# A change to a kernel

A Trainium2 kernel in raw Bass. Each change is traced through the code before it is run; then its result is given, and at the end why.

## The inputs

From the reference program:

~~~python
D_MODEL = 1024
BATCH = 1
SEQ = 256
DEPTH = 2
N_A_LAYERS = DEPTH // 2
N_B_LAYERS = DEPTH - N_A_LAYERS
POOL_WINDOWS = (2, 4, 8, 16)
N_POOL_GROUPS = len(POOL_WINDOWS)
POOL_GROUP = D_MODEL // N_POOL_GROUPS
N_HEADS = 16
QK_NOPE_DIM = 128
QK_ROPE_DIM = 64
QK_DIM = QK_NOPE_DIM + QK_ROPE_DIM
V_DIM = 128
Q_LORA_RANK = 256
KV_LORA_RANK = 128
ROPE_THETA = 10000.0
Q_BLOCK = 128
D_FF = 2816
RMS_EPS = 1e-6
N_EVEN = (DEPTH + 1) // 2
N_ODD = DEPTH // 2
N_NORMS = 6
D_FF_2 = ((8 * D_MODEL // 3 + 127) // 128) * 128
FFN_RES = 0.5
SB_HEADS = 8
SB_HEAD_DIM = 64
SB_WIDTH = SB_HEADS * SB_HEAD_DIM
SB_BLOCK = 128
CONV_CH = D_MODEL // 2
CONV_WIDTH = 31
EVEN_IN = 3 * SB_WIDTH + 2 * CONV_CH
EVEN_OUT = SB_WIDTH + CONV_CH
GLA_HEADS = 4
GLA_KEY = D_MODEL // 2
GLA_VAL = D_MODEL
GLA_DK = GLA_KEY // GLA_HEADS
GLA_DV = GLA_VAL // GLA_HEADS
GATE_RANK = 16
GATE_TAU = 16.0
GLA_CHUNK = 64
ODD_IN = 2 * GLA_KEY + 2 * GLA_VAL + GATE_RANK
NORM_EPS = 1e-6
def setup_inputs(seed=0):
    out = dict(first_inputs(seed))
    for name, value in second_inputs(seed + 1).items():
        if name != "x":
            out[name + "_2"] = value
    return out
def setup_inputs(seed=0):
    import zlib
    import numpy as np
    out = dict(_drawn_inputs(seed))
    spreads = {}
    factors = {'ffn_pre_norm': 2.786,
     'ffn_post_norm': 3.488,
     'kv_in_norm': 7.073,
     'ckv_norm': 7.119,
     'q_lora_norm': 8.0,
     'conv_ln_b_2': 3.471,
     'gla_b_gate_2': 8.0}
    for name, (base, spread) in spreads.items():
        noise = np.random.default_rng([zlib.crc32(name.encode()), seed]).standard_normal(out[name].shape)
        drawn = base * np.exp(spread * noise) if base else spread * noise
        out[name] = __import__('jax').numpy.asarray(drawn.astype(out[name].dtype))
    for name, factor in factors.items():
        out[name] = (out[name] * factor).astype(out[name].dtype)
    return out
~~~

## The kernel

This version passes the check below. Parts that the changes do not touch are left out, as marked.

~~~python
import concourse.bass as bass
from concourse import mybir
from contextlib import ExitStack
P = 128
TOKENS, D, F = 256, 1024, 2816
TT = TOKENS // P
KD = D // P
NF = F // P
HEADS, ROPE, NOPE = 16, 64, 128
GROUP = 4
SB_PAIRS = 4
CONV_W, CONV_TILES = 31, 4
PE_TAPS = (0, 3, 3, 3)
POOL_REACH = 2 * P
GLA_HEADS, GLA_DV = 4, 256
LEVELS = 7
EPS = 1e-6
# ... lines 18 to 23 left out
COL = {name: KD * i for i, name in enumerate(PRE_GAINS)}
# ... lines 25 to 30 left out
ROW_USERS = ("pool", "final", "ffn4", "hyb", "ffn5", "ffn6", "gla", "ffn7")
def stage_plan(stages):
    plan, at = [], dict(a=0, b=0, update=0, norm=0, square=0, xt=0, ffn=0, row=0, y=0, scaled=0, deferred=0, turned=0)
    for kind, i in stages:
# ... lines 35 to 48 stand in the diff
        rooted = 0 if kind == "mla" else pre
        mid = {"kv": 2, "mla": 2, "hyb": 2, "gla": 8}.get(kind, 0)
        if kind == "mla":
# ... lines 52 to 58 stand in the diff
        at["b"] += B_TILES.get(kind, 0)
        at["norm"] += rooted + mid + (2 if second else 0)
        at["square"] = s["square_post"] + (4 if second else 0)
        at["xt"] += kind != "final" and not reuse
        at["turned"] += kind != "final" and not reuse
        at["ffn"] += kind == "ffn"
        at["row"] += name in ROW_USERS
        at["update"] += kind != "kv"
        at["y"] += kind not in ("kv", "final")
        at["scaled"] += kind != "final" and not reuse and not raw
        at["deferred"] += late
    return plan, at
def build(nc, wa, wb, x, cols_in, rows_in, ident_in, trig_in, pool_in, penal_in, sb_in, gla_in, gate_in, taps_in,
# ... lines 72 to 74 left out
    plan, total = stage_plan(stages)
    NA, NB, NORMS = total["a"], total["b"], total["norm"] + 2
    kinds = [s["kind"] for s in plan]
    ctx = ExitStack()
    with ctx:
        def sb(name, shape, dt=f32):
            return ctx.enter_context(nc.sbuf_tensor(name, shape, dt))
        def sem(name):
            return ctx.enter_context(nc.semaphore(name))
        rawA = [sb(f"rawA{i}", [P, 2048]) for i in range(2)]
        rawB = [sb(f"rawB{i}", [P, 1024]) for i in range(2)]
        hiA = [sb(f"hiA{i}", [P, 2048], f32r) for i in range(2)]
        loA = [sb(f"loA{i}", [P, 2048], f32r) for i in range(2)]
# ... lines 88 to 90 left out
        xs = sb("xs", [P, TT, D])
        ms = sb("ms", [P, NORMS, 2])
        ms_eps = sb("ms_eps", [P, NORMS])
        rstd = sb("rstd", [P, NORMS])
        minus_half = sb("minus_half", [P, 1])
        act_warm = sb("act_warm", [P, 16])
        xh = sb("xh", [P, KD, TOKENS], f32r)
        xl = sb("xl", [P, KD, TOKENS], f32r)
        flag = sb("flag", [P, 2])
        half_line = sb("half_line", [P, 8])
        act_s = sb("act_s", [P, 2, TOKENS])
        act_h = sb("act_h", [P, 2, TOKENS])
# ... lines 103 to 106 left out
        ident = sb("ident", [P, P])
# ... lines 108 to 112 left out
        k_rope = sb("k_rope", [P, 2, TOKENS])
# ... lines 114 to 120 left out
        X = ctx.enter_context(nc.psum_tensor("X", [P, 4, 512], f32))
        Y = ctx.enter_context(nc.psum_tensor("Y", [P, 4, 512], f32))
# ... lines 123 to 152 left out
        root = arena[:, 12000:12000 + TOKENS]
# ... lines 154 to 161 left out
        kv_rot = rg.take(2, TOKENS)
# ... lines 163 to 219 left out
        a_hi, a_lo, a_free = sem("a_hi"), sem("a_lo"), sem("a_free")
# ... lines 221 to 224 left out
        phase_loaded = {k: sem(f"{k}_loaded") for k in ("pool", "mla", "hyb", "gla")}
# ... lines 226 to 228 left out
        ms_done, eps_done, rstd_done = sem("ms_done"), sem("eps_done"), sem("rstd_done")
        ln_eps = sem("ln_eps")
        sum_eps = sem("sum_eps")
        diag_done, xt_psum, xh_done, xl_done = sem("diag_done"), sem("xt_psum"), sem("xh_done"), sem("xl_done")
        oh_done, ol_done = sem("oh_done"), sem("ol_done")
        y_part, h_done = sem("y_part"), sem("h_done")
        root_psum, root_done, gate_scaled, up_scaled = (sem(n) for n in ("root_psum", "root_done", "gate_scaled", "up_scaled"))
        vec_chain = sem("vec_chain")
        gate_psum, up_psum, silu_done = sem("gate_psum"), sem("up_psum"), sem("silu_done")
        prod_done, prod_hi, prod_lo = sem("prod_done"), sem("prod_hi"), sem("prod_lo")
        out_done = sem("out_done")
# ... lines 240 to 245 stand in the diff
        mproj_psum, mproj_free = sem("mproj_psum"), [sem("mproj_free0"), sem("mproj_free1")]
        mscore_psum, mmax_done, mexp_done, mp_done = (sem(n) for n in ("mscore_psum", "mmax_done", "mexp_done", "mp_done"))
        mp_t, mpt_done, mo_psum, mo_hi, mo_lo = (sem(n) for n in ("mp_t", "mpt_done", "mo_psum", "mo_hi", "mo_lo"))
        sg_psum, ssig_done, sgated, conv_done = (sem(n) for n in ("sg_psum", "ssig_done", "sgated", "conv_done"))
# ... lines 250 to 271 left out
        def head_gain(k):
            at = COL["gla_ng"] + k % 2
# ... lines 274 to 286 left out
        def bank_view(tile, *dims):
            names = "abcd"[:len(dims)]
            spec = "p (" + " ".join(names) + ") -> p " + " ".join(names)
            return tile[:, :].rearrange(spec, **dict(zip(names, dims)))
        def wait_y(engine, s, t, half=1):
            engine.wait_ge(y_part, 4 * s["y"] + 2 * t + half + 1)
        def wait_h(engine, s, t, half=1):
            if s["update"] == 0:
                engine.wait_ge(x_loaded[t], 16)
            else:
                place = 2 * half + t if s["crossed"] else 2 * t + half
                engine.wait_ge(h_done, 4 * (s["update"] - 1) + place + 1)
# ... lines 299 to 353 left out
        def _(pool):
            nc.gpsimd.memset(minus_half[:, :], -0.5).then_inc(half_set, 1)
            nc.gpsimd.memset(flag[:, 0:1], 0.0).then_inc(a_free, 2)
# ... lines 357 to 368 left out
            for s in plan:
                def power(n):
                    nc.gpsimd.tensor_tensor(rstd[:, n:n + 1], ms_eps[:, n:n + 1], minus_half[:, :],
                                            ALU.pow).then_inc(rstd_done, 1)
# ... lines 373 to 377 left out
                def sum_power(n, square):
                    sums_taken[0] += 1
                    pool.wait_ge(ms_done, square)
                    nc.gpsimd.tensor_scalar(ms_eps[:, n:n + 1], ms[:, n, 0:1], ms[:, n, 1:2], EPS, ALU.add, ALU.add
                                            ).then_inc(sum_eps, 1)
# ... lines 383 to 389 stand in the diff
                    if s["kind"] == "pool" or s["raw"]:
                        sum_power(s["norm"] + 1, s["square"] + 4)
                    else:
                        powers(s["norm"] + 1, s["norm"] + 2)
# ... lines 394 to 399 left out
                if s["a"] == 0 and "pool" in kinds:
                    n = plan[1]["a"]
                    gain = row_gain[0].rearrange("p (g r c) -> p g r c", g=4, r=1).broadcast_to([P, 4, 2, 256])
                    raw = rawA[n % 2].rearrange("p (g r c) -> p g r c", g=4, r=2)
                    pool.wait_ge(row_loaded[0], 16)
                    pool.wait_ge(a_loaded[n % 2], loads(n, n % 2))
                    nc.gpsimd.tensor_tensor(raw, raw, gain, ALU.mult).then_inc(pool_weighted, 1)
                while pending:
                    load_row(pending.pop())
                for k in before_mixer:
# ... lines 410 to 412 left out
                    if k == "mla":
                        pool.dma_start(trig, trig_in).then_inc(phase_loaded[k], 16)
                        pool.dma_start(mask_r[:, :], penal_in).then_inc(phase_loaded[k], 16)
                        nc.gpsimd.tensor_copy(ident_r[:, :], ident[:, :]).then_inc(m_set, 1)
                        nc.gpsimd.memset(k_rope.rearrange("p a b -> p (a b)"), 0.0).then_inc(m_set, 1)
# ... lines 418 to 428 left out
                if s["kind"] == "kv":
                    n = s["norm_mid"]
                    pool.wait_ge(kv_eps, 1)
                    nc.gpsimd.tensor_tensor(rstd[:, n:n + TT], ms_eps[:, n:n + TT],
                                            minus_half.broadcast_to([P, TT]), ALU.pow).then_inc(rstd_done, TT)
                elif s["kind"] == "hyb":
                    n = s["norm_mid"]
                    pool.wait_ge(ln_eps, 1)
                    nc.gpsimd.tensor_tensor(rstd[:, n:n + TT], ms_eps[:, n:n + TT],
                                            minus_half.broadcast_to([P, TT]), ALU.pow).then_inc(rstd_done, TT)
                elif s["kind"] == "gla":
                    n = s["norm"]
                    pool.wait_ge(rstd_done, n + TT)
# ... lines 442 to 451 left out
                    for lo, hi in ((0, 4), (4, 7), (7, 8)):
                        eps_taken[0] += 1
                        pool.wait_ge(eps_done, eps_taken[0])
                        nc.gpsimd.tensor_tensor(rstd[:, n + lo:n + hi], ms_eps[:, n + lo:n + hi],
                                                minus_half.broadcast_to([P, hi - lo]), ALU.pow
                                                ).then_inc(rstd_done, hi - lo)
# ... lines 458 to 467 left out
        def _(act):
# ... lines 469 to 473 left out
            def split_A(n, p, part=None):
                if isinstance(n, int) and n >= NA:
                    return
                if part != 1 or isinstance(n, int) and n == 0:
                    act.wait_ge(a_loaded[p], loads(n, p))
                    act.wait_ge(a_free, n + 1)
# ... lines 480 to 486 left out
            def head_quarter(q):
# ... lines 488 to 491 left out
                if q == 0:
                    act.wait_ge(a_free, 1)
# ... lines 494 to 496 left out
            def split_B(n, p):
                act.wait_ge(b_loaded[p], loads(n, p))
                act.wait_ge(b_free, n + 1)
                nc.scalar.activation(hiB[p][:, :], rawB[p][:, :], ACT.Copy).then_inc(b_hi, 1)
            def mean_square(n, src, junk, scale, part=0):
                nc.scalar.activation(junk, src, ACT.Square, scale=scale,
                                     accum_out=ms[:, n, part:part + 1]).then_inc(ms_done, 1)
            def norm_in(s):
                if not s["reuse"]:
                    for t in range(TT):
                        for half in range(2):
                            wait_h(act, s, t, half)
                            mean_square(s["norm"] + t, h[:, t, HALF[half]], Y[:, 2 * t + half, :], D ** -0.5, half)
            def raw_squares(s, t):
# ... lines 511 to 516 stand in the diff
                    if k >= 6:
                        act.wait_ge(xl_done, KD * s["xt"] + k - 1)
                    nc.scalar.activation(xh[:, k, :], x_slot(k), ACT.Copy,
                                         scale=cols[:, COL[gain] + k:COL[gain] + k + 1]).then_inc(xh_done, 1)
                    if s["a"] == 0 and k in HEAD_AFTER:
                        head_quarter(HEAD_AFTER.index(k))
            def second_hi(kv, gain, ks):
                for k in ks:
                    act.wait_ge(xl_done, KD * kv["xt"] + (k + 1 if k < 4 else KD))
# ... lines 526 to 529 left out
            def norm_out(s):
                for t in range(TT):
                    for half in range(2):
# ... lines 533 to 535 left out
                        junk = (act_s, act_h)[half].rearrange("p a b -> p (a b)")
                        mean_square(s["norm_post"] + t, Y[:, 2 * t + half, :], junk, D ** -0.5, half)
            def ffn(s):
                a, b, e = s["a"], s["b"], NF * s["ffn"]
                warm(ACT.Silu)
                if a == 0:
# ... lines 542 to 553 stand in the diff
                    xt_hi(s, s["name"])
                if a == 0:
                    split_A(1, 1, 0).then_inc(head_hi, 1)
# ... lines 557 to 586 stand in the diff
                        latent_hi()
                    act.wait_ge(prod_done, e + 1 + f)
                    nc.scalar.activation(act_hh[:, p, :], act_h[:, p, :], ACT.Copy).then_inc(prod_hi, 1)
                    if not first:
                        split_A(a + 2 + f, (a + p) % 2)
                step(0, 0, first=True)
                step(1, 1)
                with act.Fori(1, NF // 2 - 1) as j:
                    step(2 * j, 0)
                    step(2 * j + 1, 1)
                step(NF - 2, 0)
                step(NF - 1, 1, last=True)
                if a == 0:
                    act.wait_ge(const_loaded, 16)
                if s["second"]:
                    norm_out(s)
            def pooling(s):
# ... lines 604 to 615 stand in the diff
            def latent_root():
                act.wait_ge(kv_root, 1)
                nc.scalar.activation(kv_r, Y[:, 1, 0:TOKENS], ACT.Copy).then_inc(kv_root_out, 1)
            def latent_hi():
                act.wait_ge(ckv_normed, 1)
                nc.scalar.activation(ckvh[:, :], kv_n, ACT.Copy).then_inc(ckv_hi, 1)
            def mla(s):
# ... lines 623 to 666 left out
                def copy_pt(i):
# ... lines 668 to 670 left out
                    nc.scalar.activation(m_pt[:, i % 2, :], p_bank(i)[:, 0:384], ACT.Copy).then_inc(mpt_done, 1)
                def out_hi(i):
                    act.wait_ge(mo_psum, i + 1)
                    nc.scalar.activation(oh(i), o_bank(i), ACT.Copy).then_inc(mo_hi, 1)
# ... lines 675 to 697 left out
            def hyb(s):
# ... lines 699 to 710 left out
                def pair_in(p):
                    act.wait_ge(sqk_psum, p + 1)
                    bank = pair_bank(p)
                    for r in range(2):
                        rows = slice(64 * r, 64 * r + 64)
# ... lines 716 to 801 left out
            def gla(s):
# ... lines 803 to 820 left out
                for t in range(TT):
                    act.wait_ge(ggate_psum, t + 1)
                    sl = slice(512 * t, 512 * t + 512)
                    nc.scalar.activation(g_abs[:, sl], Y[:, 1 + t, :], ACT.Abs).then_inc(g_chain, 1)
                for t in range(TT):
                    sl = slice(512 * t, 512 * t + 512)
# ... lines 827 to 829 left out
                for t in range(TT):
                    sl = slice(512 * t, 512 * t + 512)
# ... lines 832 to 880 left out
                    mean_square(s["norm_mid"] + c, y_tile(t)[:, GLA_DV * i:GLA_DV * (i + 1)],
                                act_s[:, c % 2, :], GLA_DV ** -0.5)
# ... lines 883 to 907 left out
        def _(dve):
# ... lines 909 to 937 left out
            def add_eps(n, square, halves=True):
                dve.wait_ge(ms_done, square)
                nc.vector.tensor_scalar(ms_eps[:, n:n + 1], ms[:, n, 0:1], ms[:, n, 1:2] if halves else EPS,
                                        EPS if halves else None, ALU.add, *([ALU.add] if halves else [])
                                        ).then_inc(eps_done, 1)
            def norm_in(s, dst=None, src=None):
                for t in range(TT):
                    n = s["norm"] + t
                    if t and s["kind"] != "pool":
                        add_eps(n, s["square"] + 2 * t + 2)
                    dve.wait_ge(rstd_done, n + 1)
                    nc.vector.tensor_scalar((dst or diag)(t), src(t) if src else ident[:, :], rstd[:, n:n + 1],
                                            None, ALU.mult).then_inc(diag_done, 1)
# ... lines 951 to 970 left out
            def plain(s, factor, t, half):
                cut = HALF[half]
                wait_y(dve, s, t, half)
                nc.vector.scalar_tensor_tensor(h[:, t, cut], Y[:, 2 * t + half, :], factor, h[:, t, cut],
                                               ALU.mult, ALU.add).then_inc(h_done, 1)
            def update(s, factor):
# ... lines 977 to 989 left out
                def add(t, half):
                    cut, n = HALF[half], s["norm_post"] + t
                    dve.wait_ge(vec_chain, chain0 + 2 * t + half + 1)
                    dve.wait_ge(rstd_done, n + 1)
                    nc.vector.scalar_tensor_tensor(h[:, t, cut], xs[:, t, cut], rstd[:, n:n + 1], h[:, t, cut],
                                                   ALU.mult, ALU.add).then_inc(h_done, 1)
# ... lines 996 to 1006 left out
            def ffn(s):
                a, b, e = s["a"], s["b"], NF * s["ffn"]
                halved = s["early"] and not s["ahead"]
# ... lines 1010 to 1014 left out
                    add_eps(s["norm"], s["square"] + 1, halves=False)
# ... lines 1016 to 1018 left out
                    add_eps(s["norm"] + 1, s["square"] + 2, halves=False)
                    dve.wait_ge(a_hi, a + 2)
                    half_A(a + 1, 1, a_lo)
                elif a == 0:
                    dve.wait_ge(head_hi, 4)
                    nc.vector.tensor_tensor(loA[1][:, 0:D], rawA[1][:, 0:D], hiA[1][:, 0:D].bitcast(f32), ALU.subtract
                                            ).then_inc(head_lo, 1)
                    dve.wait_ge(a_hi, 2)
                    nc.vector.tensor_tensor(loA[1][:, D:2 * D], rawA[1][:, D:2 * D],
                                            hiA[1][:, D:2 * D].bitcast(f32), ALU.subtract).then_inc(a_lo, 1)
                else:
# ... lines 1030 to 1036 stand in the diff
                    split_B(b + f, (b + p) % 2)
# ... lines 1038 to 1058 stand in the diff
                                            ALU.subtract).then_inc(prod_lo, 1)
                    if first and s["reuse"]:
                        latent_lo()
                    if not last:
                        split_A(a + 2 + f, (a + p) % 2)
                step(0, 0, first=True)
                step(1, 1)
                with dve.Fori(1, NF // 2 - 1) as j:
# ... lines 1067 to 1077 left out
            def final(s):
                gain = wait_row(s)
                for t in range(TT):
                    n = s["norm"] + t
                    if t:
                        add_eps(n, s["square"] + 2 * t + 2)
                    dve.wait_ge(rstd_done, n + 1)
                    for half in range(2):
                        cut = HALF[half]
                        nc.vector.scalar_tensor_tensor(h[:, t, cut], h[:, t, cut], rstd[:, n:n + 1], gain[:, cut],
                                                       ALU.mult, ALU.mult).then_inc(h_done, 1)
            def rotate(out_ap, straight, swapped, tmp, done):
                chain[0] += 2
                nc.vector.tensor_tensor(tmp[:, 0, :], straight, trig[:, 0, :], ALU.mult).then_inc(vec_chain, 1)
                nc.vector.tensor_tensor(tmp[:, 1, :], swapped, trig[:, 1, :], ALU.mult).then_inc(vec_chain, 1)
# ... lines 1093 to 1099 stand in the diff
                second_lo("ffn2", range(4))
                split_A(s["a"] + 2, (s["a"] + 2) % 2)
                second_lo("ffn2", range(4, KD))
            def latent_keys():
                dve.wait_ge(phase_loaded["mla"], 32)
                dve.wait_ge(kv_psum, 2)
                chain[0] += 2
# ... lines 1107 to 1121 stand in the diff
                                               ALU.mult, ALU.mult).then_inc(ckv_normed, 1)
            def latent_lo():
                dve.wait_ge(ckv_normed, 1)
                dve.wait_ge(ckv_hi, 1)
                nc.vector.tensor_tensor(ckvl[:, :], kv_n, ckvh[:, :].bitcast(f32), ALU.subtract).then_inc(ckv_lo, 1)
            def mla(s):
                a, b = s["a"], s["b"]
                xt_lo(s, "mla")
                split_B(b, b % 2)
                for t in range(TT):
                    token = s["norm"] + t
                    dve.wait_ge(ms_done, s["square"] + 2 * t + 2)
                    link(nc.vector.tensor_scalar(ms_eps[:, token:token + 1], ms[:, token, 0:1], ms[:, token, 1:2], EPS,
                                                 ALU.add, ALU.add))
                for t in range(TT):
                    n, token = s["norm_mid"] + t, s["norm"] + t
                    dve.wait_ge(ms_done, s["square_mid"] + t + 1)
                    nc.vector.scalar_tensor_tensor(ms_eps[:, n:n + 1], ms_eps[:, token:token + 1], EPS, ms[:, n, 0:1],
                                                   ALU.mult, ALU.add).then_inc(eps_done, 1)
                for t in range(TT):
                    n = s["norm_mid"] + t
                    dve.wait_ge(rstd_done, n + 1)
# ... lines 1144 to 1174 left out
                def normalise(i):
                    dve.wait_ge(mexp_done, 2 * i + 2)
                    link(nc.vector.reciprocal(m_rsum[:, i, :], m_sum[:, i, :]))
                    for t in range(TT):
                        c0, c1 = (0, P) if t == 0 else (P, 384)
                        nc.vector.tensor_scalar(m_p[:, i % 2, c0:c1], m_p[:, i % 2, c0:c1], m_rsum[:, i, t:t + 1],
                                                None, ALU.mult).then_inc(mp_done, 1)
# ... lines 1182 to 1212 left out
            def hyb(s):
# ... lines 1214 to 1242 left out
                def gate(c):
# ... lines 1244 to 1318 left out
            def gla(s):
# ... lines 1320 to 1347 left out
                def head_out(c):
                    i, t = GLA_ORDER[c]
                    n = s["norm_mid"] + c
                    sl = slice(GLA_DV * i, GLA_DV * (i + 1))
# ... lines 1352 to 1422 left out
        def _(pe):
            owed = []
# ... lines 1425 to 1428 left out
            def mm(*args, **kw):
                return say(nc.tensor.matmul(*args, **kw))
            def by_weights(out_ap, wh, wl, k, first, last, th=xh, tl=xl):
                mm(out_ap, wh, th[:, k, :], start=first, stop=False)
                mm(out_ap, wh, tl[:, k, :], start=False, stop=False)
                return mm(out_ap, wl, th[:, k, :], start=False, stop=last)
# ... lines 1435 to 1444 left out
            def transposes(s, t, parts=(0, 1), fill=(0, 0)):
                if t == 0 and s["kind"] == "hyb":
                    keep_busy(34)
                if not s["raw"]:
                    pe.wait_ge(diag_done, 2 * s["scaled"] + t + 1)
                for part in parts:
                    if s["raw"]:
                        keep_busy(fill[part])
                        wait_h(pe, s, t, part)
                    for k in (range(0, 3), range(3, KD))[part]:
                        dst, src = x_slot(k)[:, P * t:P * t + P], h[:, t, P * k:P * k + P]
                        if s["raw"]:
                            ins = nc.tensor.transpose(dst, src, ident[:, :])
                        else:
                            ins = nc.tensor.matmul(dst, src, diag(t), start=True, stop=True)
                        if k == 0 and t == 0:
                            say(ins)
                        if t == TT - 1:
                            ins.then_inc(xt_psum, 1)
            def first_transposes(s):
                before = plan[plan.index(s) - 1]["kind"]
                if s["crossed"]:
                    transposes(s, 0, (0,), (6, 0))
                    transposes(s, 1, (0,), (12, 0))
                    transposes(s, 0, (1,), (0, 2))
                    return
                if before == "final":
                    transposes(s, 0, (0, 1), (14, 2))
                elif before == "mla":
                    transposes(s, 0, (1,))
                elif not s["early"]:
                    transposes(s, 0)
                transposes(s, 1, (0,), (8, 0) if before == "final" else (0, 0))
# ... lines 1478 to 1481 left out
            def opening(s, out_aps, done, one_bank=False):
                n = s["a"]
                wait_A(n)
                wh, wl = bank_view(hiA[n % 2], 2, KD, P), bank_view(loA[n % 2], 2, KD, P)
                first_transposes(s)
                late = (1, 0) if s["crossed"] else (0, 1)
# ... lines 1488 to 1503 left out
            def wait_x(s, k=KD - 1):
                if s["reuse"]:
                    pe.wait_ge(ol_done, k + 1)
                else:
                    pe.wait_ge(xl_done, KD * s["xt"] + k + 1)
            def wait_A(n):
                pe.wait_ge(a_lo, n + 1)
            def column_block(n, j, width, out_ap):
                wh = bank_view(hiA[n % 2], width, KD, P)
                wl = bank_view(loA[n % 2], width, KD, P)
# ... lines 1514 to 1516 left out
            def first_block(s, out_ap, other_ap, done, other_done, between=None):
                n = s["a"]
                for j, dst in enumerate((out_ap, other_ap)):
                    if n:
                        wait_A(n)
                    wh, wl = bank_view(hiA[n % 2], 2, KD, P), bank_view(loA[n % 2], 2, KD, P)
# ... lines 1523 to 1537 left out
            def row_tile(n, k0, rows, width, act_of, dst, first, last, marks=False, between=None, last_half=None):
                wh = bank_view(hiA[n % 2], rows, width)
                wl = bank_view(loA[n % 2], rows, width)
                for t in range(TT):
                    for half in range(width // 512):
                        if t and half and last_half:
                            last_half()
                        for r in range(rows):
                            ah, al = act_of(k0 + r)
                            sl = slice(512 * half, 512 * half + 512)
# ... lines 1548 to 1555 left out
                else:
                    ins.then_inc(a_free, 1)
            def x_of(k):
                return xh[:, k, :], xl[:, k, :]
            def y_half(t, half):
                return Y[:, 2 * t + half, :]
            def ffn(s):
                a, b, e = s["a"], s["b"], NF * s["ffn"]
                def latent_variance():
                    ones = cols[:, COL["ones"]:COL["ones"] + 2]
                    pe.wait_ge(kv_squared, 1)
                    for t in range(TT):
# ... lines 1568 to 1573 stand in the diff
                        ins = mm(Y[:, 1, P * t:P * t + P], rstd[:, n + t:n + t + 1].broadcast_to([P, P]), ident[:, :],
                                 start=True, stop=True)
                    ins.then_inc(kv_root, 1)
                if a == 0:
# ... lines 1578 to 1580 left out
                def block_of(f, p, j, between=None):
                    pa = (a + p) % 2
                    wh, wl = bank_view(hiA[pa], 2, KD, P), bank_view(loA[pa], 2, KD, P)
                    for k in range(KD):
                        if k == (2 if s["reuse"] else 5 if a else 6) and between:
                            between()
                        ins = by_weights(X[:, 2 * p + j, 0:TOKENS], wh[:, j, k, :], wl[:, j, k, :], k,
                                         k == 0, k == KD - 1, tokens_h(s), tokens_l(s))
                    ins.then_inc((gate_psum, up_psum)[j], 1)
                def block_late(f, p, j, between=None):
                    pa = (a + p) % 2
                    wh, wl = bank_view(hiA[pa], 2, KD, P), bank_view(loA[pa], 2, KD, P)
                    out_ap = X[:, 2 * p + j, 0:TOKENS]
                    halved = s["early"] and not s["ahead"] and j == 0
# ... lines 1595 to 1609 left out
                    ins.then_inc((gate_psum, up_psum)[j], 1)
                def roots():
                    for t in range(TT):
                        n = s["norm"] + t
                        pe.wait_ge(rstd_done, n + 1)
                        ins = mm(Y[:, 0, P * t:P * t + P], rstd[:, n:n + 1].broadcast_to([P, P]), ident[:, :],
                                 start=True, stop=True)
                    ins.then_inc(root_psum, 1)
                def gate_up(f, p, fresh=False):
                    if fresh and a == 0:
                        pe.wait_ge(head_lo, 4)
                    else:
# ... lines 1622 to 1628 stand in the diff
                    owed.append(a_free)
                def down_half(p, t, half, first=False, last=False):
                    pb = (b + p) % 2
                    sl = slice(512 * half, 512 * half + 512)
                    out_ap, ah, al = y_half(t, half), act_hh[:, p, P * t:P * t + P], act_hl[:, p, P * t:P * t + P]
                    wh, wl = hiB[pb][:, sl], loB[pb][:, sl]
                    if not (t and half):
                        return by_tokens(out_ap, ah, al, wh, wl, first, last)
                    mm(out_ap, ah, wh, start=first, stop=False)
# ... lines 1638 to 1668 left out
                pe.wait_ge(b_lo, b + NF - 1)
                pe.wait_ge(prod_lo, e + NF - 1)
# ... lines 1671 to 1673 left out
                pe.wait_ge(b_lo, b + NF)
                pe.wait_ge(prod_lo, e + NF)
# ... lines 1676 to 1682 left out
            def pooling(s):
# ... lines 1684 to 1704 left out
                wl = bank_view(loA[n % 2], 4, 2, 256)
                for t in range(TT):
                    for g in range(4):
                        if t == 0:
                            wait_x(s, 2 * g + 1)
                        for r in range(2):
                            ah, al = x_of(2 * g + r)
                            ins = by_tokens(y_tile(t)[:, 256 * g:256 * g + 256], ah[:, P * t:P * t + P],
                                            al[:, P * t:P * t + P], wh[:, g, r, :], wl[:, g, r, :],
                                            r == 0, r == 1)
                        if g % 2:
# ... lines 1716 to 1739 stand in the diff
                def bank(g, c):
                    if 4 * g + c // 2:
                        pe.wait_ge(mproj_free[c % 2], 4 * g + c // 2)
                def values(g):
# ... lines 1744 to 1751 left out
                wh, wl = bank_view(hiA[a % 2], KD, 256), bank_view(loA[a % 2], KD, 256)
                for k in range(KD):
                    pe.wait_ge(xh_done, KD * s["xt"] + k + 1)
# ... lines 1755 to 1825 left out
                def scores(i):
# ... lines 1827 to 1836 left out
                    for t in range(TT):
                        keys = P * (t + 1)
                        dst = X[:, 2 + i % 2, P * t:P * t + keys]
# ... lines 1840 to 1851 left out
                def weigh(i):
# ... lines 1853 to 1858 left out
                    dst = o_bank(i)
# ... lines 1860 to 1886 left out
            def hyb(s):
# ... lines 1888 to 1892 left out
                def taps(c):
                    pe.wait_ge(sgated, c + 1)
                    for j in range(PE_TAPS[c]):
                        at = P * (sum(PE_TAPS[:c]) + j)
# ... lines 1897 to 1908 left out
                def values(n, j, between=None):
                    wait_A(n)
                    wh, wl = bank_view(hiA[n % 2], 4, 512), bank_view(loA[n % 2], 4, 512)
# ... lines 1912 to 1948 left out
                def weigh(i):
# ... lines 1950 to 1953 left out
                    dst = Y[r, 2 + p % 2, 0:TOKENS]
# ... lines 1955 to 2159 left out
    ident = np.eye(P, dtype=np.float32)
# ... lines 2161 to 2173 left out
    before = (i[:, None] < i[None, :]).astype(np.float32)
# ... lines 2175 to 2189 left out
    gla = np.concatenate(level + mask, 1)
# ... lines 2191 to 2206 left out
    for kind, i in STAGES:
# ... lines 2208 to 2253 left out
    pre = (w["ffn_pre_norm"][0], w["mix_norm"][0], w["ffn_post_norm"][0], w["kv_in_norm"], w["ffn_pre_norm"][1],
           w["mix_norm"][1], w["ffn_post_norm"][1], g2[0, 0], g2[0, 2], g2[0, 4], g2[1, 0], g2[1, 2], g2[1, 4])
# ... lines 2256 to 2261 left out
    rows = np.stack([w["pool_scale"][0], w["final_norm"], g2[0, 1], g2[0, 3], g2[0, 5], g2[1, 1], g2[1, 3],
                     g2[1, 5]])
    gate = np.concatenate([w["gla_w_gate_2"][0], w["gla_b_gate_2"], np.zeros((P - 17, 512), np.float32)])
    ident, trig, pool, causal, sbc, gla = shape_constants()
# ... lines 2266 to 2283 left out
~~~

## The check

Each version is built for the chip and then run in the instruction-level simulator with its race detector on. The run must end, and the outputs must be finite and agree with the reference within bounds. A version can fail by a data race, a semaphore race, a deadlock, NaN or inf, wrong values, a read of memory that it has not written, or a refusal by the build. The simulator fills memory that was never written with NaN and refuses most reads of bytes that still belong to an earlier tile.

## Change 1, to the kernel above

~~~diff
--- before.py
+++ after.py
@@ -35,14 +35,14 @@
         name = kind + str(i) if kind == "ffn" else kind
         second = kind in ("hyb", "gla") or (kind == "ffn" and i >= 4)
         reuse = bool(plan) and plan[-1]["kind"] == "kv"
-        late = kind == "ffn" and not reuse
-        raw = late or kind in ("mla", "gla")
+        late = kind == "ffn"
+        raw = late and not reuse or kind in ("kv", "mla", "gla")
         mixers = [p["kind"] for p in plan if p["kind"] != "final"]
         ahead = bool(mixers) and mixers[-1] == "ffn"
         before = plan[-1] if plan else None
         crossed = bool(before) and before["second"] and raw
         early = raw and bool(before) and not crossed and before["kind"] in ("ffn", "mla")
-        opened = late and bool(plan)
+        opened = late and not reuse and bool(plan)
         s = dict(at, kind=kind, i=i, name=name, second=second, reuse=reuse, late=late, raw=raw, ahead=ahead,
                  crossed=crossed, early=early, opened=opened)
         pre = 0 if reuse else 2
@@ -52,7 +52,7 @@
             s["norm"] = plan[0]["norm"]
         s["norm_mid"] = at["norm"] + rooted
         s["norm_post"] = s["norm_mid"] + mid
-        s["square_mid"] = at["square"] + pre * (1 if late else 2)
+        s["square_mid"] = at["square"] + pre * (1 if late or kind == "kv" else 2)
         s["square_post"] = s["square_mid"] + (0 if kind == "kv" else mid)
         plan.append(s)
         at["a"] += A_TILES[kind]
@@ -240,6 +240,7 @@
         kv_psum, kv_squared, kv_var, kv_eps = (sem(n) for n in ("kv_psum", "kv_squared", "kv_var", "kv_eps"))
         kv_root, kv_root_out, ckv_normed = (sem(n) for n in ("kv_root", "kv_root_out", "ckv_normed"))
         ckv_hi, ckv_lo = sem("ckv_hi"), sem("ckv_lo")
+        kv_rotated = sem("kv_rotated")
         k_rope_done, m_set = sem("k_rope_done"), sem("m_set")
         nope_lo = sem("nope_lo")
         cq_psum, cqs_done, cq_t, cq_hi, cq_lo = (sem(n) for n in ("cq_psum", "cqs_done", "cq_t", "cq_hi", "cq_lo"))
@@ -383,7 +384,7 @@
                     pool.wait_ge(sum_eps, sums_taken[0])
                     power(n)
                 before_mixer = {"ffn1": ("mla",), "final": ("hyb",), "ffn5": ("gla",)}.get(s["name"], ())
-                if s["late"]:
+                if s["late"] and not s["reuse"] or s["kind"] == "kv":
                     powers(s["norm"], s["norm"] + 2)
                 elif not s["reuse"] and s["kind"] != "mla":
                     sum_power(s["norm"], s["square"] + 2)
@@ -511,6 +512,9 @@
                 for half in range(2):
                     wait_h(act, s, t, half)
                     mean_square(s["norm"] + t, h[:, t, HALF[half]], xs[:, t, HALF[half]], D ** -0.5, half)
+            def token_square(s, t):
+                wait_h(act, s, t)
+                mean_square(s["norm"] + t, h[:, t, :], xs[:, t, :], D ** -0.5)
             def xt_hi(s, gain, ks=range(KD)):
                 for k in ks:
                     act.wait_ge(xt_psum, KD * s["turned"] + (k + 1 if k < 4 else KD))
@@ -542,12 +546,9 @@
                     act.wait_ge(gain_loaded, 16)
                 if s["reuse"]:
                     latent_square()
-                def token_square(t):
-                    mean_square(s["norm"] + t, h[:, t, :], xs[:, t, :], D ** -0.5)
                 halved = s["early"] and not s["ahead"]
                 if halved:
-                    wait_h(act, s, 0)
-                    token_square(0)
+                    token_square(s, 0)
                 elif a and not s["ahead"]:
                     split_A(a + 1, (a + 1) % 2)
                 if not s["reuse"]:
@@ -557,30 +558,25 @@
                     split_A(1, 1, 1)
                 if halved:
                     split_A(a + 1, (a + 1) % 2, 0).then_inc(half_hi, 1)
-                    token_square(1)
+                    token_square(s, 1)
                     split_A(a + 1, (a + 1) % 2, 1)
-                elif s["late"]:
-                    token_square(0)
-                    token_square(1)
+                elif not s["reuse"]:
+                    token_square(s, 0)
+                    token_square(s, 1)
                 split_B(b, b % 2)
                 def step(f, p, first=False, last=False):
                     if first:
                         if a:
                             split_A(a + 2, a % 2, 0)
-                        if s["late"]:
-                            act.wait_ge(root_psum, s["deferred"] + 1)
-                            nc.scalar.activation(root, Y[:, 0, 0:TOKENS], ACT.Copy).then_inc(root_done, 1)
+                        act.wait_ge(root_psum, s["deferred"] + 1)
+                        nc.scalar.activation(root, Y[:, 0, 0:TOKENS], ACT.Copy).then_inc(root_done, 1)
                         if s["reuse"]:
                             latent_root()
                         split_A(a + 2, a % 2, 1 if a else 0)
                     else:
                         split_B(b + f, (b + p) % 2)
-                    if s["late"]:
-                        act.wait_ge(gate_scaled, NF * s["deferred"] + 1 + f)
-                        nc.scalar.activation(act_s[:, p, :], act_s[:, p, :], ACT.Silu).then_inc(silu_done, 1)
-                    else:
-                        act.wait_ge(gate_psum, e + 1 + f)
-                        nc.scalar.activation(act_s[:, p, :], X[:, 2 * p, 0:TOKENS], ACT.Silu).then_inc(silu_done, 1)
+                    act.wait_ge(gate_scaled, NF * s["deferred"] + 1 + f)
+                    nc.scalar.activation(act_s[:, p, :], act_s[:, p, :], ACT.Silu).then_inc(silu_done, 1)
                     if first and a == 0:
                         split_A(a + 2, a % 2, 1)
                     if first and s["reuse"]:
@@ -604,12 +600,13 @@
                 norm_in(s)
                 xt_hi(s, "pool")
             def latent(s):
-                norm_in(s)
                 xt_hi(s, "kv", range(6))
                 second_hi(s, "ffn2", range(4))
                 xt_hi(s, "kv", (6, 7))
                 split_A(s["a"] + 2, (s["a"] + 2) % 2)
                 second_hi(s, "ffn2", range(4, KD))
+                token_square(s, 0)
+                token_square(s, 1)
             def latent_square():
                 act.wait_ge(kv_psum, 1)
                 nc.scalar.activation(kv_sq, Y[:, 2, 0:TOKENS], ACT.Square, scale=P ** -0.5).then_inc(kv_squared, 1)
@@ -1030,7 +1027,7 @@
                     split_A(a + 1, (a + 1) % 2)
                 if s["reuse"]:
                     latent_eps(plan[plan.index(s) - 1])
-                if s["late"] and not halved:
+                if not s["reuse"] and not halved:
                     for t in range(1 if s["opened"] else 0, TT):
                         add_eps(s["norm"] + t, s["square"] + t + 1, halves=False)
                 def step(f, p, first=False, last=False):
@@ -1038,21 +1035,19 @@
                     gate, up = X[:, 2 * p, 0:TOKENS], X[:, 2 * p + 1, 0:TOKENS]
                     if first and s["opened"]:
                         gate, up = Y[:, 2, 0:TOKENS], Y[:, 3, 0:TOKENS]
-                    if s["late"]:
-                        if first:
-                            dve.wait_ge(root_done, s["deferred"] + 1)
-                        dve.wait_ge(gate_psum, e + 1 + f)
-                        nc.vector.tensor_tensor(act_s[:, p, :], gate, root, ALU.mult
-                                                ).then_inc(gate_scaled, 1)
-                        dve.wait_ge(up_psum, e + 1 + f)
-                        nc.vector.tensor_tensor(act_h[:, p, :], up, root, ALU.mult).then_inc(up_scaled, 1)
-                        dve.wait_ge(up_scaled, NF * s["deferred"] + 1 + f)
-                        up = act_h[:, p, :]
+                    if first:
+                        dve.wait_ge(root_done, s["deferred"] + 1)
+                    dve.wait_ge(gate_psum, e + 1 + f)
+                    nc.vector.tensor_tensor(act_s[:, p, :], gate, root, ALU.mult
+                                            ).then_inc(gate_scaled, 1)
+                    dve.wait_ge(up_psum, e + 1 + f)
+                    nc.vector.tensor_tensor(act_h[:, p, :], up, root, ALU.mult).then_inc(up_scaled, 1)
                     if first and s["reuse"]:
                         latent_norm()
+                        latent_rotated()
+                    dve.wait_ge(up_scaled, NF * s["deferred"] + 1 + f)
                     dve.wait_ge(silu_done, e + 1 + f)
-                    dve.wait_ge(up_psum, e + 1 + f)
-                    nc.vector.tensor_tensor(act_h[:, p, :], act_s[:, p, :], up, ALU.mult
+                    nc.vector.tensor_tensor(act_h[:, p, :], act_s[:, p, :], act_h[:, p, :], ALU.mult
                                             ).then_inc(prod_done, 1)
                     dve.wait_ge(prod_hi, e + 1 + f)
                     nc.vector.tensor_tensor(act_hl[:, p, :], act_h[:, p, :], act_hh[:, p, :].bitcast(f32),
@@ -1093,7 +1088,6 @@
                 dve.wait_ge(vec_chain, chain[0])
                 nc.vector.tensor_tensor(out_ap, tmp[:, 0, :], tmp[:, 1, :], ALU.add).then_inc(done, 1)
             def latent(s):
-                norm_in(s)
                 xt_lo(s, "kv", range(4))
                 split_A(s["a"] + 1, (s["a"] + 1) % 2)
                 xt_lo(s, "kv", range(4, KD))
@@ -1107,15 +1101,23 @@
                 nc.vector.tensor_tensor(kv_rot[:, 0, :], Y[:, 3, 0:TOKENS], trig[:, 0, :], ALU.mult).then_inc(vec_chain, 1)
                 nc.vector.tensor_tensor(kv_rot[:, 1, :], Y[:, 3, TOKENS:512], trig[:, 1, :], ALU.mult).then_inc(vec_chain, 1)
                 dve.wait_ge(vec_chain, chain[0])
+                nc.vector.tensor_tensor(kv_rot[:, 0, :], kv_rot[:, 0, :], kv_rot[:, 1, :], ALU.add
+                                        ).then_inc(kv_rotated, 1)
+            def latent_rotated():
+                dve.wait_ge(kv_rotated, 1)
                 dve.wait_ge(m_set, 2)
                 for r in range(2):
                     rows = slice(64 * r, 64 * r + 64)
-                    nc.vector.tensor_tensor(k_rope[rows, r, :], kv_rot[rows, 0, :], kv_rot[rows, 1, :], ALU.add
+                    nc.vector.tensor_tensor(k_rope[rows, r, :], kv_rot[rows, 0, :], root[rows, :], ALU.mult
                                             ).then_inc(k_rope_done, 1)
             def latent_eps(s):
-                n = s["norm_mid"]
+                n, token = s["norm_mid"], s["norm"]
+                for t in range(TT):
+                    add_eps(token + t, s["square"] + t + 1, halves=False)
+                dve.wait_ge(rstd_done, token + TT)
                 dve.wait_ge(kv_var, 1)
-                nc.vector.tensor_scalar(ms_eps[:, n:n + TT], Y[:, 0, 0:2 * TT:2], EPS, None, ALU.add).then_inc(kv_eps, 1)
+                nc.vector.scalar_tensor_tensor(ms_eps[:, n:n + TT], ms_eps[:, token:token + TT], EPS, Y[:, 0, 0:2 * TT:2],
+                                               ALU.mult, ALU.add).then_inc(kv_eps, 1)
             def latent_norm():
                 dve.wait_ge(kv_root_out, 1)
                 nc.vector.scalar_tensor_tensor(kv_n, Y[:, 2, 0:TOKENS], cols[:, COL["ckv"]:COL["ckv"] + 1], kv_r,
@@ -1568,6 +1570,12 @@
                         ins = mm(Y[:, 0, 2 * t:2 * t + 2], kv_sq[:, P * t:P * t + P], ones, start=True, stop=True)
                     ins.then_inc(kv_var, 1)
                 def latent_roots():
+                    pe.wait_ge(rstd_done, plan[plan.index(s) - 1]["norm_mid"] + TT)
+                    for t in range(TT):
+                        token = plan[plan.index(s) - 1]["norm"] + t
+                        ins = mm(Y[:, 0, P * t:P * t + P], rstd[:, token:token + 1].broadcast_to([P, P]),
+                                 ident[:, :], start=True, stop=True)
+                    ins.then_inc(root_psum, 1)
                     n = plan[plan.index(s) - 1]["norm_mid"]
                     pe.wait_ge(rstd_done, n + TT)
                     for t in range(TT):
@@ -1622,7 +1630,7 @@
                         pe.wait_ge(a_lo, a + f + 1)
                     if not fresh:
                         pe.wait_ge(prod_done, e - 1 + f)
-                    block_of(f, p, 0, (roots if s["late"] else latent_roots) if fresh else None)
+                    block_of(f, p, 0, (latent_roots if s["reuse"] else roots) if fresh else None)
                     if fresh and a == 0:
                         pe.wait_ge(a_lo, 2)
                     block_of(f, p, 1)
@@ -1716,24 +1724,38 @@
                             ins.then_inc(y_part, 1)
                 owed.append(a_free)
             def latent(s):
-                transposes(s, 0)
-                transposes(s, 1)
-                for j in range(2):
-                    n = s["a"] + j
-                    wait_A(n)
-                    wh = bank_view(hiA[n % 2], 4, 512)
-                    wl = bank_view(loA[n % 2], 4, 512)
+                first_transposes(s)
+                def latent_bank(q):
+                    return Y[:, 2, 0:TOKENS] if q == 0 else Y[:, 3, TOKENS * (q - 1):TOKENS * q]
+                n = s["a"]
+                wait_A(n)
+                wh, wl = bank_view(hiA[n % 2], 4, 512), bank_view(loA[n % 2], 4, 512)
+                for k in range(4):
                     for q in range(3):
-                        dst = Y[:, 2, 0:TOKENS] if q == 0 else Y[:, 3, TOKENS * (q - 1):TOKENS * q]
-                        for r in range(4):
-                            k = 4 * j + r
-                            if q == 0:
-                                wait_x(s, k)
-                            sl = slice(P * q, P * q + P)
-                            ins = by_weights(dst, wh[:, r, sl], wl[:, r, sl], k, k == 0 and q < 2, k == KD - 1 and q != 1)
-                        if j == 1 and q != 1:
-                            ins.then_inc(kv_psum, 1)
-                    owed.append(a_free)
+                        if (k, q) == (0, 1):
+                            transposes(s, 1, (1,))
+                        if q == 0:
+                            pe.wait_ge(xh_done, KD * s["xt"] + k + 1)
+                        sl = slice(P * q, P * q + P)
+                        mm(latent_bank(q), wh[:, k, sl], xh[:, k, :], start=k == 0 and q < 2, stop=False)
+                        mm(latent_bank(q), wl[:, k, sl], xh[:, k, :], start=False, stop=False)
+                for k in range(4):
+                    wait_x(s, k)
+                    for q in range(3):
+                        mm(latent_bank(q), wh[:, k, P * q:P * q + P], xl[:, k, :], start=False, stop=False)
+                owed.append(a_free)
+                n = s["a"] + 1
+                wait_A(n)
+                wh, wl = bank_view(hiA[n % 2], 4, 512), bank_view(loA[n % 2], 4, 512)
+                for q in range(3):
+                    for r in range(4):
+                        if q == 0:
+                            wait_x(s, 4 + r)
+                        sl = slice(P * q, P * q + P)
+                        ins = by_weights(latent_bank(q), wh[:, r, sl], wl[:, r, sl], 4 + r, False, r == 3 and q != 1)
+                    if q != 1:
+                        ins.then_inc(kv_psum, 1)
+                owed.append(a_free)
             def mla(s):
                 a, b = s["a"], s["b"]
                 first_transposes(s)
~~~

### Trace

1. Hunks in order.
   - `stage_plan`: `late` covers ffn2. `raw` gains kv and stays off for ffn2, so `early`, `scaled`, `deferred` and `opened` follow. `square_mid` of kv advances by 2.
   - New semaphore `kv_rotated`.
   - Pool: kv takes `powers(norm, norm+2)`.
   - ACT: `token_square(s, t)` is hoisted, with a `wait_h`. ffn2 gets the root copy and SBUF Silu. `latent` drops `norm_in` and ends with two token squares (`ms`, `xs`).
   - DVE: the scaled gate and up path runs in every ffn. `latent_rotated` writes `k_rope`. `latent_eps` becomes a two-part computation. `latent` drops `norm_in`.
   - PE: `latent_roots` also writes `Y[:,0,0:256]` and increments `root_psum`. `latent` opens with `first_transposes` and reorders its matmuls into `Y` banks 2 and 3.

2. Plan counts. The earlier stages are ffn0, pool, ffn1, then kv, then ffn2. kv has `second` false before it, so `crossed` is false and `early` is true (before is ffn). ffn2 has `raw` false, so `early`, `halved` and `opened` are false. kv no longer adds to `scaled`. It also no longer increments `diag_done`, since DVE's `norm_in` is gone and `transposes` skips the diag wait when raw. These agree. `ms_done` for kv is now two increments. `square_mid` = at+2 and `square_post` equals it, so the next stage starts two later. ffn2 takes no squares. `deferred` rises by one for ffn2, which now makes one `root_psum`, one `root_done`, 22 `gate_scaled` and 22 `up_scaled`. Counts close.

3. Transposes. Does every slot get written once? `first_transposes` for early kv after an ffn skips t=0 and does t=1 part 0 (k 0..2). `latent` adds t=1 part 1 at (0,1). The t=0 half must come from the end of ffn1, in lines left out. That tail already has to serve the ffn2-to-mla pair, which is early in the passing code too. The tail's exact condition is unseen.

4. Where the latents land while transposes continue. The body of `x_slot` is left out. The waits `k + 1 if k < 4 else KD` fit the first four slots in banks of their own and the rest sharing banks. Opened ffns put their first gate and up in `Y[:, 2]` and `Y[:, 3]`, which fits those two banks being free of slots. Are the ffn1 outputs in banks 2 and 3 read before the latents overwrite them? (0,0) writes bank 2 after `transposes(s,1,(0,))`, whose `wait_h(pe, s, 1, 0)` follows the DVE `plain` read of bank 2. (0,1) writes bank 3 after `transposes(s,1,(1,))`, which waits for h half 1, after bank 3 was read. Closed by the placement.

5. Accumulation flags. q=0 starts bank 2 at k=0. q=1 starts bank 3, clearing the bits of the whole bank. q=2 begins with start False and finds clear bits, so it overwrites, as the Trainium skill's PSUM page says of flags over a bank × quadrant. After that none starts again: part two passes False. Products: `wh·xh`, `wl·xh`, then `wh·xl` for k 0..3, and all three for 4..7. The set is complete. `kv_psum` is incremented after q=0 and after q=2, 2 in all.

6. Can PE, ACT and DVE block in `latent`? PE's first matmul waits xh 1, which needs only `xt_psum` 1 from part 0. ACT does xh 0..5 and `second_hi` 0..3 (xl 1..4), then xh 6 and 7 (xl 5 and 6). DVE does xl 0..3, then split a+1. Its hi half was made by ffn1's last ACT step (a+2+21 = kv a+1). Then it does xl 4..7. PE's second loop needs xl 1..4. Its owed `a_free` then rides on a later instruction, and the next matmul needs a_lo of a+1 and xl 5. xl 5 needs only xh 5, given before ACT's split of a+2 waits for that free. DVE's split of a+2 follows ACT's. No cycle.

7. Token squares: `ms[:, n, 0:1]` with scale D^-0.5 over all 1024 columns, junk to `xs`, after `wait_h` half 1. `latent_eps` calls `add_eps(..., halves=False)` at square+1 and +2, reading only part 0, which is written. Pool takes those through `powers`. DVE then waits `rstd_done` token+2, so its read of its own `ms_eps` is ordered through Pool and back. Pool's next kv work waits `kv_eps`, which comes later, so the loop does not close on itself. The `kv_var` wait depends on ACT's `latent_square` and PE, not on this.

8. Legality and arithmetic of `scalar_tensor_tensor(ms_eps, EPS, Y[:,0,0:2*TT:2])`: one PSUM input, both of width 2. The unscaled latent has variance v, and the wanted value is r(v r²+eps)^-0.5 = (v+eps/r²)^-0.5, with 1/r² = ms+EPS. The formula gives exactly that. The gate, up and rope values are linear and get `root`, which is the correct factor.

9. `latent_roots` writes `Y[:,0]` over `kv_var`'s columns. It waits `rstd_done` norm_mid+2, reached only after `kv_eps`, which is carried by the DVE instruction that read those columns. ACT reads bank 0 while PE writes bank 1: different banks. The down products reuse banks 0..3 after `prod_lo`, which follows root_done, `latent_norm` and `prod_done` on DVE. Closed.

10. First ffn2 step. ACT's `split_A(a+2, a%2, 0)` needs tile a freed. PE frees it without needing root, through the gate and up products of f=0 and the next block. ACT then copies root and kv_r. DVE takes `root_done`, scales gate and up, runs `latent_norm` (needs kv_root_out) and `latent_rotated`, then waits for silu. ACT silu needs only `gate_scaled`, and `latent_hi` needs `ckv_normed`. Order is consistent. Trips f=1, 10 and 21 wait NF·deferred+2, +11 and +22, and all are supplied. At f=2 PE waits `prod_done` e+1, after the DVE reads of X banks 0 and 1.

11. `kv_rot` is summed in place after the `vec_chain` wait, with identical patterns. `kv_rotated` is incremented once and waited once. `k_rope` takes `root[rows]` and `kv_rot[rows]` from the same start partition, after `root_done` and `m_set` 2. `k_rope_done` still totals 2.

12. Could `root` at arena 12000 overlap a buffer live in ffn2? The layout lines are left out. `trig`, `mask_r`, `ident_r` and `k_rope` are prepared in ffn1's Pool trip, when ffn1 also uses `root`. The reused ffn2 tokens and `ckvh` or `ckvl` cannot be placed from the printed lines.

13. Weighing. No printed line yields a fault. The riskiest new access is the latent write into `Y[:,2]` and `Y[:,3]` during the remaining transposes, closed by `wait_h` inside `transposes(s, 1, (0,))` and the interleaved `transposes(s, 1, (1,))`. What remains is unseen arena aliasing and the ffn tail. A pass is forecast.

Verdict before the run: it passes the check (chance of passing: 82 in 100).

### Result

The version passed the check. It also gave the right result on a Trainium2 chip.

## Why change 1 passed

A near version failed with a data race:

~~~text
PsumBankConflict: PSUM bank conflict (core 0): PE WRITE(Y) and the earlier Activation READ(Y) both use PSUM bank 5, partitions 0-31, and nothing orders them: the earlier instruction is Activation instruction #247 and engine PE is only synchronized with Activation instructions through #244.
Prior Instruction I-1022 : ACT Activation wait:S[root_psum]>=3 out=[dt.float32@arena_set+12000:[[15384, 128], [1, 256]]] in=[dt.float32@Y_set+768:[[2048, 128], [1, 256]], 0, 1, 0] func=ActivationFunctionType.Copy  update:S[root_done]++1
[cut]
~~~

From that version to this one:

~~~diff
--- before.py
+++ after.py
@@ -570,6 +570,5 @@
                             split_A(a + 2, a % 2, 0)
                         act.wait_ge(root_psum, s["deferred"] + 1)
-                        nc.scalar.activation(root, Y[:, 1, TOKENS:512] if s["reuse"] else Y[:, 0, 0:TOKENS], ACT.Copy
-                                             ).then_inc(root_done, 1)
+                        nc.scalar.activation(root, Y[:, 0, 0:TOKENS], ACT.Copy).then_inc(root_done, 1)
                         if s["reuse"]:
                             latent_root()
@@ -1572,8 +1571,8 @@
                     ins.then_inc(kv_var, 1)
                 def latent_roots():
+                    pe.wait_ge(rstd_done, plan[plan.index(s) - 1]["norm_mid"] + TT)
                     for t in range(TT):
                         token = plan[plan.index(s) - 1]["norm"] + t
-                        pe.wait_ge(rstd_done, token + 1)
-                        ins = mm(Y[:, 1, TOKENS + P * t:TOKENS + P * t + P], rstd[:, token:token + 1].broadcast_to([P, P]),
+                        ins = mm(Y[:, 0, P * t:P * t + P], rstd[:, token:token + 1].broadcast_to([P, P]),
                                  ident[:, :], start=True, stop=True)
                     ins.then_inc(root_psum, 1)
~~~

The place most easily broken is bank sharing in `latent_roots`. PE makes the token root, raises `root_psum`, and goes on to the second root in `Y[:, 1, P * t:P * t + P]`. ACT reads the first root as soon as `root_psum` is met, and the printed code gives PE no wait on `root_done` there.

The near version put the token root in `Y[:, 1, TOKENS + P * t:...]`. The message's read, `Y_set+768` with 256 elements, is exactly `Y[:, 1, TOKENS:512]`, the upper half of that bank; the columns differ, the bank does not. The message does not name the PE instruction. It is likely the second root's matmul, because later writes to that bank are ordered behind `kv_root_out` and `prod_lo`.

Here the token root goes to `Y[:, 0, ...]`, so the overlapping read and write use different banks. Bank 0 still holds the variance that DVE reads in `latent_eps`, so the `pe.wait_ge(rstd_done, ... ["norm_mid"] + TT)` now stands before the token roots: Pool gives those increments only after `kv_eps`, which the reading instruction raises.

The deciding rule, guard PSUM by bank × quadrant and not by address, is on the Trainium skill's PSUM page, and the message enforces it.

The trace in hindsight. The forecast was right. Step 9 decided it: "ACT reads bank 0 while PE writes bank 1: different banks", together with the `norm_mid` wait that protects the `kv_var` columns. The near version's message turns on the first of these two facts; the wait protects the variance in bank 0, which the message does not mention.



Step 3 rested on the left-out tail of ffn1, step 4 partly on the left-out `x_slot`, and step 12 on the left-out arena layout. The pass settles these in the simulator, where no race or overwritten buffer was met. The chip run gave the right result as well. Step 13 named the latent banks as the riskiest access, while the near run shows the root bank was a tighter place.

To carry over. When a change adds a second PSUM result that another engine reads while PE goes on writing, compare banks rather than columns. If a bank is reused instead, find the wait that covers its previous reader.
